# Retiming of the first weight load, the residual park, the conv-output transposes and layer norm, and a row-split of the last block's add and store

A Trainium2 kernel in raw Bass, reviewed for correctness before it was run.

## The reference

~~~python
import math
import jax, jax.numpy as jnp
from jax import lax
import numpy as np
D_MODEL = 2048
BATCH = 1
SEQ = 256
DEPTH = 2
HEAD_DIM = 128
N_HEADS = 8
N_KV_HEADS = 2
IDX_HEADS = 16
IDX_DIM = 64
MAX_TOPK = 256
Q_BLOCK = 128
CONV_CH = 512
CONV_WIDTH = 31
MEM_LEN = 256
MEM_HEADS = 4
FFN_DIM = 4 * D_MODEL
ROPE_THETA = 500000.0
ROT_FRACTION = 4
N_BRANCH = 3
EPS = 1e-6
ATTN_DIM = N_HEADS * HEAD_DIM
KV_DIM = N_KV_HEADS * HEAD_DIM
MEM_DIM = MEM_HEADS * HEAD_DIM
SPLITS = (ATTN_DIM, KV_DIM, KV_DIM, IDX_HEADS * IDX_DIM, IDX_DIM, IDX_HEADS,
          2 * CONV_CH, MEM_DIM, N_BRANCH * D_MODEL)
N_IN = sum(SPLITS)
kernel_name = "hybrid_dsa_conformer_memory_gated_block"
def rms_norm(x, g):
    xf = x.astype(jnp.float32)
    y = xf * lax.rsqrt(jnp.mean(xf * xf, axis=-1, keepdims=True) + EPS)
    return (y * g.astype(jnp.float32)).astype(x.dtype)
def layer_norm(x, g, b):
    xf = x.astype(jnp.float32)
    mu = jnp.mean(xf, axis=-1, keepdims=True)
    var = jnp.mean(jnp.square(xf - mu), axis=-1, keepdims=True)
    y = (xf - mu) * lax.rsqrt(var + EPS)
    return (y * g.astype(jnp.float32) + b.astype(jnp.float32)).astype(x.dtype)
def rope_tables(positions, rot_dim):
    half = rot_dim // 2
    inv_freq = ROPE_THETA ** (-jnp.arange(half, dtype=jnp.float32) * 2.0 / rot_dim)
    ang = positions.astype(jnp.float32)[..., None] * inv_freq
    return jnp.cos(ang)[:, :, None, :], jnp.sin(ang)[:, :, None, :]
def apply_partial_rope(t, cos, sin):
    half = cos.shape[-1]
    rot = 2 * half
    tf = t.astype(jnp.float32)
    t1, t2, tp = tf[..., :half], tf[..., half:rot], tf[..., rot:]
    out = jnp.concatenate([t1 * cos - t2 * sin, t2 * cos + t1 * sin, tp], axis=-1)
    return out.astype(t.dtype)
def dsa_sparse_attention(q, k, v, iq, ik, iw):
    B, S = q.shape[0], q.shape[1]
    topk = min(MAX_TOPK, S // 4)
    nb = S // Q_BLOCK
    group = N_HEADS // N_KV_HEADS
    scale = HEAD_DIM ** -0.5
    idx_scale = (IDX_DIM ** -0.5) * (IDX_HEADS ** -0.5)
    key_pos = jnp.arange(S, dtype=jnp.int32)
    starts = jnp.arange(nb, dtype=jnp.int32) * Q_BLOCK
    gather = jax.vmap(lambda t, i: t[i])
    def to_blocks(t):
        return t.reshape((B, nb, Q_BLOCK) + t.shape[2:]).swapaxes(0, 1)
    def block(args):
        qb, iqb, iwb, t0 = args
        s_idx = jnp.einsum('bqhd,bsd->bqhs', iqb, ik).astype(jnp.float32)
        index = jnp.einsum('bqh,bqhs->bqs', iwb.astype(jnp.float32),
                           jax.nn.relu(s_idx)) * idx_scale
        q_pos = t0 + jnp.arange(Q_BLOCK, dtype=jnp.int32)
        causal = key_pos[None, :] <= q_pos[:, None]
        index = jnp.where(causal[None], index, -jnp.inf)
        sel_val, sel_idx = lax.top_k(index, topk)
        valid = jnp.isfinite(sel_val)
        k_sel = gather(k, sel_idx)
        v_sel = gather(v, sel_idx)
        qg = qb.reshape(B, Q_BLOCK, N_KV_HEADS, group, HEAD_DIM)
        logits = jnp.einsum('bqkgd,bqnkd->bqkgn', qg, k_sel).astype(jnp.float32) * scale
        logits = jnp.where(valid[:, :, None, None, :], logits, -jnp.inf)
        p = jax.nn.softmax(logits, axis=-1).astype(v.dtype)
        o = jnp.einsum('bqkgn,bqnkd->bqkgd', p, v_sel)
        return o.reshape(B, Q_BLOCK, N_HEADS * HEAD_DIM)
    out = lax.map(block, (to_blocks(q), to_blocks(iq), to_blocks(iw), starts))
    return out.swapaxes(0, 1).reshape(B, S, N_HEADS * HEAD_DIM)
def memory_cross_attention(q, mk, mv):
    B, S = q.shape[0], q.shape[1]
    logits = jnp.einsum('bshd,bmhd->bhsm', q, mk).astype(jnp.float32) * (HEAD_DIM ** -0.5)
    p = jax.nn.softmax(logits, axis=-1).astype(mv.dtype)
    o = jnp.einsum('bhsm,bmhd->bshd', p, mv)
    return o.reshape(B, S, MEM_HEADS * HEAD_DIM)
def conformer_conv(glu_in, conv_in_b, conv_w, conv_b, ln_g, ln_b):
    a, gte = jnp.split(glu_in + conv_in_b, 2, axis=-1)
    u = a * jax.nn.sigmoid(gte)
    y = lax.conv_general_dilated(
        u, conv_w[:, None, :].astype(u.dtype), window_strides=(1,),
        padding=[(CONV_WIDTH - 1, 0)],
        dimension_numbers=('NWC', 'WIO', 'NWC'),
        feature_group_count=CONV_CH) + conv_b
    y = layer_norm(y, ln_g, ln_b)
    return jax.nn.silu(y)
def setup_inputs(seed: int = 0) -> dict:
    key = jax.random.key(seed)
    ks = jax.random.split(key, 32)
    def nrm(k, shape, fan_in, extra=1.0):
        return jax.random.normal(k, shape, jnp.float32) * (fan_in ** -0.5) * extra
    def gain(k, shape):
        return 1.0 + 0.1 * jax.random.normal(k, shape, jnp.float32)
    def bias(k, shape):
        return 0.02 * jax.random.normal(k, shape, jnp.float32)
    res_scale = (2 * DEPTH) ** -0.5
    x = jax.random.normal(ks[0], (BATCH, SEQ, D_MODEL), jnp.float32)
    mem = jax.random.normal(ks[1], (BATCH, MEM_LEN, D_MODEL), jnp.float32)
    offsets = jax.random.randint(ks[2], (BATCH, 1), 0, 1024, dtype=jnp.int32)
    positions = offsets + jnp.arange(SEQ, dtype=jnp.int32)[None, :]
    return {
        "x": x,
        "mem": mem,
        "positions": positions,
        "norm1_g": gain(ks[3], (DEPTH, D_MODEL)),
        "w_in": nrm(ks[4], (DEPTH, D_MODEL, N_IN), D_MODEL),
        "q_norm_g": gain(ks[5], (DEPTH, HEAD_DIM)),
        "k_norm_g": gain(ks[6], (DEPTH, HEAD_DIM)),
        "mem_norm_g": gain(ks[7], (DEPTH, D_MODEL)),
        "w_mem_kv": nrm(ks[8], (DEPTH, D_MODEL, 2 * MEM_DIM), D_MODEL),
        "mq_norm_g": gain(ks[9], (DEPTH, HEAD_DIM)),
        "mk_norm_g": gain(ks[10], (DEPTH, HEAD_DIM)),
        "conv_in_b": bias(ks[11], (DEPTH, 2 * CONV_CH)),
        "conv_w": nrm(ks[12], (DEPTH, CONV_WIDTH, CONV_CH), CONV_WIDTH),
        "conv_b": bias(ks[13], (DEPTH, CONV_CH)),
        "conv_ln_g": gain(ks[14], (DEPTH, CONV_CH)),
        "conv_ln_b": bias(ks[15], (DEPTH, CONV_CH)),
        "gate_b": bias(ks[16], (DEPTH, N_BRANCH * D_MODEL)),
        "w_attn_o": nrm(ks[17], (DEPTH, ATTN_DIM, D_MODEL), ATTN_DIM),
        "w_mem_o": nrm(ks[18], (DEPTH, MEM_DIM, D_MODEL), MEM_DIM),
        "w_conv_o": nrm(ks[19], (DEPTH, CONV_CH, D_MODEL), CONV_CH),
        "conv_o_b": bias(ks[20], (DEPTH, D_MODEL)),
        "w_out": nrm(ks[21], (DEPTH, D_MODEL, D_MODEL), D_MODEL, res_scale),
        "norm2_g": gain(ks[22], (DEPTH, D_MODEL)),
        "w_up": nrm(ks[23], (DEPTH, D_MODEL, FFN_DIM), D_MODEL),
        "w_down": nrm(ks[24], (DEPTH, FFN_DIM, D_MODEL), FFN_DIM, res_scale),
    }
def reference(x, mem, positions, norm1_g, w_in, q_norm_g, k_norm_g, mem_norm_g,
              w_mem_kv, mq_norm_g, mk_norm_g, conv_in_b, conv_w, conv_b,
              conv_ln_g, conv_ln_b, gate_b, w_attn_o, w_mem_o, w_conv_o,
              conv_o_b, w_out, norm2_g, w_up, w_down):
    B, S, _ = x.shape
    M = mem.shape[1]
    cos_h, sin_h = rope_tables(positions, HEAD_DIM // ROT_FRACTION)
    cos_i, sin_i = rope_tables(positions, IDX_DIM // ROT_FRACTION)
    bounds = np.cumsum(SPLITS)[:-1].tolist()
    for l in range(DEPTH):
        h = rms_norm(x, norm1_g[l])
        proj = h @ w_in[l]
        q, k, v, iq, ik, iw, glu_in, mq, gates = jnp.split(proj, bounds, axis=-1)
        q = apply_partial_rope(rms_norm(q.reshape(B, S, N_HEADS, HEAD_DIM), q_norm_g[l]), cos_h, sin_h)
        k = apply_partial_rope(rms_norm(k.reshape(B, S, N_KV_HEADS, HEAD_DIM), k_norm_g[l]), cos_h, sin_h)
        v = v.reshape(B, S, N_KV_HEADS, HEAD_DIM)
        iq = apply_partial_rope(iq.reshape(B, S, IDX_HEADS, IDX_DIM), cos_i, sin_i)
        ik = apply_partial_rope(ik[:, :, None, :], cos_i, sin_i)[:, :, 0, :]
        y_attn = dsa_sparse_attention(q, k, v, iq, ik, iw) @ w_attn_o[l]
        m = rms_norm(mem, mem_norm_g[l])
        mkv = (m @ w_mem_kv[l]).reshape(B, M, 2, MEM_HEADS, HEAD_DIM)
        mk = rms_norm(mkv[:, :, 0], mk_norm_g[l])
        mv = mkv[:, :, 1]
        mq = rms_norm(mq.reshape(B, S, MEM_HEADS, HEAD_DIM), mq_norm_g[l])
        y_mem = memory_cross_attention(mq, mk, mv) @ w_mem_o[l]
        y_conv = conformer_conv(glu_in, conv_in_b[l], conv_w[l], conv_b[l],
                                conv_ln_g[l], conv_ln_b[l]) @ w_conv_o[l] + conv_o_b[l]
        g = jax.nn.sigmoid(gates + gate_b[l]).reshape(B, S, N_BRANCH, D_MODEL)
        merged = g[:, :, 0] * y_attn + g[:, :, 1] * y_mem + g[:, :, 2] * y_conv
        x = x + merged @ w_out[l]
        h2 = rms_norm(x, norm2_g[l])
        x = x + jnp.square(jax.nn.relu(h2 @ w_up[l])) @ w_down[l]
    return x
_drawn_inputs = setup_inputs
def setup_inputs(seed=0):
    import zlib
    import numpy as np
    out = dict(_drawn_inputs(seed))
    spreads = {}
    factors = {'q_norm_g': 6.547,
     'k_norm_g': 6.44,
     'mem_norm_g': 8.0,
     'mq_norm_g': 8.0,
     'mk_norm_g': 8.0,
     'conv_in_b': 8.0,
     'conv_b': 5.302,
     'conv_ln_b': 8.0,
     'gate_b': 8.0,
     'conv_o_b': 7.017}
    for name, (base, spread) in spreads.items():
        noise = np.random.default_rng([zlib.crc32(name.encode()), seed]).standard_normal(out[name].shape)
        drawn = base * np.exp(spread * noise) if base else spread * noise
        out[name] = __import__('jax').numpy.asarray(drawn.astype(out[name].dtype))
    for name, factor in factors.items():
        out[name] = (out[name] * factor).astype(out[name].dtype)
    return out
~~~

## The kernel before

This version passed the check below.

Parts that the change does not touch are left out, as marked.

~~~python
from contextlib import ExitStack
import numpy as np
import concourse.bass as bass
from concourse import mybir
F32 = mybir.dt.float32
F32R = mybir.dt.float32r
I32 = mybir.dt.int32
ALU = mybir.AluOpType
ACT = mybir.ActivationFunctionType
AX_X = mybir.AxisListType.X
P = 128
LAYERS = 2
SEQ = 256
T = SEQ // P
D = 2048
KT = D // P
HEAD = 128
HEADS, KV_HEADS, MEM_HEADS = 8, 2, 4
IDX_HEADS, IDX_DIM = 16, 64
TOPK = 64
CONV = 512
TAPS = 31
FFN = 4 * D
EPS = 1e-6
COL = 512
CB = D // COL
IDX_SCALE = float(IDX_DIM) ** -0.5 * float(IDX_HEADS) ** -0.5
# ... lines 28 to 36 left out
IKW = IDX_DIM + IDX_HEADS
FRONT = 11
UNITS = 8
UP_GROUPS = 8
CHUNKS = 4
(G_GLUA, G_GLUG, G_IQ0, G_IKW, G_IQ1, G_MK, G_MV, G_MQ, G_KV, G_Q0, G_Q1) = range(FRONT)
PAIR = {g: 1 - i % 2 for i, g in enumerate(
    (G_GLUA, G_GLUG, G_IQ0, G_IQ1, G_MK, G_MV, G_MQ, G_KV, G_Q0, G_Q1))}
FRONT_CHUNKS = []
# ... lines 46 to 50 left out
FRONT_UNITS = [(g, 2 * c + i) for g, c in FRONT_CHUNKS for i in range(2)]
LAST = {g: n for n, (g, u) in enumerate(FRONT_UNITS) if u == UNITS - 1}
GROUPS = FRONT + 4 * CB + CB + 2 * FFN // COL
HALF_A, HALF_I = HEAD // 4 // 2, IDX_DIM // 4 // 2
THETA = 500000.0
TWO_PI = 6.283185307179586
PI_1 = 6.28125
PI_2 = 0.0019340515136718750
PI_3 = TWO_PI - PI_1 - PI_2
ROUND = 1.5 * 2.0 ** 23
PI_MAX = 3.1415925
UNSEEN = -(2.0 ** 127)
TAKEN = -1.5 * 2.0 ** 127
BIG = 1e30
NORM_FILL = [2, 3]
UP_NORM_FILL = 1
MEM_FILL = [[28, 29, 32, 33], [17, 20, 24, 25]]
MEM_ORDER = [1, 0]
TAPS_FILL = 10
IKW_FILL = [36, 37]
IK_FILL = 44
IQ_FILL = [[41, 42], [48, 49]]
INDEX_PAIR_AT = [49, 50, 51, 52, 54, 55, 56, 57]
SEEN = [slice(SEQ, SEQ + P), slice(0, SEQ)]
SEEN_KEYS = SEQ + P
CONV_IN_FILL = [21, 22]
MK_FILL = [57, 58]
MQ_FILL = [73, 74]
K_FILL = [81, 82]
Q_FILL = [[88, 89], [95, 97]]
CONV_OUT_FILL = [93, 95]
CONV_ROW_FILL = [108, 109]
HEAD_AT = [77, 80, 83, 86, 91, 93, 95, 97, 99, 101, 103, 105]
TOPK_AT = 62
TAP_AT = [27 + 2 * k for k in range(TAPS)]
def front_fills(l):
    f = [(TAPS_FILL, "taps", 0, 0), (IK_FILL, "ik", 0, 0)]
    f += [(n, "ikw", t, 0) for t, n in enumerate(IKW_FILL)]
    if l == 0:
        f += [(2 * b - 2, "norm", b, t) for b in range(1, CB) for t in range(T)]
    else:
        f += [(n, "norm", CB - 1, t) for t, n in enumerate(NORM_FILL)]
    f += [(n, "k", h, 0) for h, n in enumerate(K_FILL)]
    f += [(MEM_FILL[t][i], "mem", t, i) for t in range(T) for i in range(KT // 4)]
    f += [(IQ_FILL[h][t], "iq", h, t) for h in range(2) for t in range(T)]
    f += [(n, "conv_in", t, 0) for t, n in enumerate(CONV_IN_FILL)]
# ... lines 97 to 104 left out
FILLS = [front_fills(l) for l in range(LAYERS)]
EMPTY_AFTER = 4
WARM, WARM_ON = 18, 6
def taken_at(f, l):
    return f[0] + (2 if l == 0 and f[1] == "norm" else EMPTY_AFTER)
def fills_until(name, l):
    return [f[1:] for f in FILLS[l]].index(name) + 1
IKW_TAKEN, IQ_TAKEN = 35, [33, 43]
X_SQUARES, X_MEAN = 5, 6
SQUARED_RSTD_AT = 20
FIRST_SQUARES, FIRST_MEAN, FIRST_TURNS = [3, 5, 7, 8], 10, 9
MEM_SQUARES, MEM_SCALED, MEM_MEAN = [12, 14], [13, 15], 16
GLU_A_TAKEN, GLU_G_TAKEN, GLU_TANH = 12, 19, 20
ROWS_TAKEN = [52, 68, 76, 83, 91]
MV_TAKEN = 60
MASK_FREE = 62
LN_STATS, LN_APPLY, Y_TANH = 99, 100, 103
GATE_TAKEN, GATE_TANH = [12, 20, 27], [13, 21, 28]
X_BLOCK_DONE = [12 + 8 * b for b in range(CB - 1)]
BIAS_AT = 8
FRONT_DMAS = 7
FREQ_A = [float(np.float32(THETA) ** (np.float32(-2.0 * i) / np.float32(2 * HALF_A))) for i in range(HALF_A)]
FREQ_I = [float(np.float32(THETA) ** (np.float32(-2.0 * i) / np.float32(2 * HALF_I))) for i in range(HALF_I)]
A_LAYER = {"group": GROUPS, "unit": GROUPS * UNITS, "acc0": 43, "acc1": 43, "fill": 80, "tp0": 40, "tp1": 40,
           "tp_hi": 46, "score": 20, "sc0": 15, "sc1": 14, "squared": 24, "x_new": 20,
           "dve_step": 84, "pool_step": 47, "gain_in": 48, "mem_in0": 16, "mem_in1": 16, "front_in": 16 * FRONT_DMAS,
           "ln_in": 32, "bias_in": 32 * CB, "parked": 32, "x_back": 16, "mean_ready": 3, "rstd_ready": 3,
           "scaled": 10, "ik_here": 2, "ikwT_here": 1, "ik_turned": 1, "iq_turned": 2,
           "relu_ready": IDX_HEADS // 2, "relu_used": IDX_HEADS // 2, "causal_done": 2, "chosen": 1,
           "glu_here": 1, "glu_tanh": 1, "glu_done": 1, "pad_ready": 1, "conv_tap": TAPS, "conv_added": TAPS - 1,
           "ln_stat": 1,
           "ln_root": 1, "ln_done": 1, "ln_scaled": 1, "y_tanh_ready": 1, "swish_done": 1, "rows_here": 5,
# ... lines 137 to 139 left out
class Place:
    def __init__(self, names):
# ... lines 142 to 144 left out
        self.counted = set()
    def now(self, name):
        return self.n[name]
    def next(self, name, by=1):
# ... lines 149 to 164 left out
def build(nc, x, mem, positions, norm1_g, w_in, q_norm_g, k_norm_g, mem_norm_g, w_mem_kv, mq_norm_g,
# ... lines 166 to 168 left out
    with ctx:
        kb = 1024
        base = (nc.sbuf_base + 31) // 32 * 32
        ctx.enter_context(nc.sbuf_tensor("arena", [P, nc.sbuf_usable_end - base - 64], mybir.dt.uint8))
# ... lines 173 to 185 left out
        B = 96 * kb
# ... lines 187 to 193 left out
        X = 128 * kb
# ... lines 195 to 202 left out
        S = 144 * kb
        W = S + 6 * kb
# ... lines 205 to 252 left out
        NF = HALF_A + HALF_I
# ... lines 254 to 278 left out
        ROWS = [(G_MK, mk_tok[:, :, :, :], MEM_HEADS), (G_MQ, mq_tok[:, :, :, :], MEM_HEADS),
                (G_KV, kv_tok[:, :, :, :], KV_HEADS),
                (G_Q0, q_tok[:, :, 0:4], 4), (G_Q1, q_tok[:, :, 4:8], 4)]
        acc = ctx.enter_context(nc.psum_tensor("acc", [P, 2, T, COL], F32))
        tp = ctx.enter_context(nc.psum_tensor("tp", [P, 2, 4, P], F32))
        sc = ctx.enter_context(nc.psum_tensor("sc", [P, 2, T, SEQ], F32))
        sc_seen = sc[:, :, :, :].rearrange("p a t s -> p a (t s)")
        p_seen = attn_pT[:, :, :, :].rearrange("p a k s -> p a (k s)")
        x_park = nc.dram_tensor("x_park", (T, P, D), F32, kind="Internal").ap()
        def sem(name):
            return ctx.enter_context(nc.semaphore(name))
# ... lines 290 to 302 left out
        ready = sem("ready")
        waited = sem("waited")
        x_in = [sem(f"x_in{b}") for b in range(CB)]
        first_rest = sem("first_rest")
        first_gain = [sem(f"first_gain{b}") for b in range(CB)]
        pos_in = sem("pos_in")
        ikwT_here = sem("ikwT_here")
        gain_in = sem("gain_in")
        mem_in = [sem(f"mem_in{t}") for t in range(T)]
        front_in = sem("front_in")
        ln_in = sem("ln_in")
        bias_in = sem("bias_in")
        parked = sem("parked")
        x_back = sem("x_back")
        out_done = sem("out_done")
        squared = sem("squared")
        mean_ready = sem("mean_ready")
        rstd_ready = sem("rstd_ready")
        scaled = sem("scaled")
        ik_here = sem("ik_here")
        ik_turned = sem("ik_turned")
        iq_turned = sem("iq_turned")
        relu_ready = sem("relu_ready")
        relu_used = sem("relu_used")
        causal_done = sem("causal_done")
        chosen = sem("chosen")
        glu_here = sem("glu_here")
        glu_tanh = sem("glu_tanh")
        glu_done = sem("glu_done")
        pad_ready = sem("pad_ready")
        conv_tap = sem("conv_tap")
# ... lines 334 to 356 left out
        NAMES = ["group", "unit", "acc0", "acc1", "fill", "tp0", "tp1", "tp_hi", "score", "sc0", "sc1",
# ... lines 358 to 393 left out
        FRONT_SRC = {
# ... lines 395 to 403 left out
        def _(sp):
            here = Place(["unit"])
            def load(c, source):
                sp.wait_ge(lo_ready, here.next("unit", 2))
                sp.sem_inc(waited, 1)
                sp.dma_start(raw[:, c, :, 0:source.shape[-1]], source).then_inc(landed[c], 16)
            def load_up(c, source):
                sp.wait_ge(lo_ready, here.next("unit", 2))
                sp.sem_inc(waited, 1)
                sp.dma_start(raw[:, c].rearrange("p k (a n) -> p (k a) n", a=2), source).then_inc(landed[c], 16)
            for l in range(LAYERS):
                for q, (g, c) in enumerate(FRONT_CHUNKS):
                    view, c0, w = FRONT_SRC[g]
                    if l == 0 and q < CB:
                        cols = slice(q * COL, (q + 1) * COL)
                        if q == 1:
                            sp.wait_ge(first_gain[0], 16)
                            sp.sem_inc(waited, 1)
                        if q > 1:
                            sp.wait_ge(landed[q - 2], 16)
                            sp.sem_inc(waited, 1)
                        sp.dma_start(gain[:, cols], rows(norm1_g[0, cols])).then_inc(first_gain[q], 16)
                        sp.dma_start(x_tok[:, :, cols], x_rows[:, :, cols]).then_inc(x_in[q], 16)
                    if l == 0 and q == 0:
                        sp.wait_ge(lo_ready, here.next("unit", 2))
                        sp.sem_inc(waited, 1)
                        for half, there in enumerate((landed[0], first_rest)):
                            ks = slice(2 * half, 2 * half + 2)
                            sp.dma_start(raw[:, 0, ks, 0:w], view[l, c, :, ks, c0:c0 + w]).then_inc(there, 16)
                        continue
                    load(q % CHUNKS, view[l, c, :, :, c0:c0 + w])
                for cb in range(CB):
                    for i in range(3):
                        for c in range(CHUNKS):
                            load(c, v_in[l, c, :, :, bass.ds(GATE0 + i * D + cb * COL, COL)])
                    load(0, v_co[l, 0, :, :, bass.ds(cb * COL, COL)])
                    load(1, v_mo[l, 0, :, :, bass.ds(cb * COL, COL)])
                    load(2, v_ao[l, 0, :, :, bass.ds(cb * COL, COL)])
                    load(3, v_ao[l, 1, :, :, bass.ds(cb * COL, COL)])
                for b in range(CB):
                    for c in range(CHUNKS):
                        load(c, v_out[l, c, :, :, b * COL:(b + 1) * COL])
                for qu in range(FFN // D):
                    for g in range(UP_GROUPS):
                        for c in range(2):
                            load_up(2 * (g % 2) + c, v_up[l, c, :, :, bass.ds(qu * D + g * SEQ, SEQ)])
                    for b in range(CB):
                        for c in range(CHUNKS):
                            load(c, v_down[l, qu, c, :, :, b * COL:(b + 1) * COL])
            for b in range(CB):
                cols = slice(b * COL, (b + 1) * COL)
                sp.wait_ge(x_new, LAYERS * (CB + CB * FFN // D) - CB + b + 1)
                sp.dma_start(out_tokens.rearrange("t p d -> p t d")[:, :, cols], x_tok[:, :, cols]).then_inc(out_done, 16)
            sp.wait_ge(out_done, 16 * CB)
        @block.tensor
        def _(pe):
            here = Place(NAMES)
            pe.sem_inc(unit_done, 4)
            for s in (*acc_free, *tp_free, *sc_free):
                pe.sem_inc(s, 1)
            pe.wait_ge(ready, 1)
            def unit(u, a_hi, a_lo, kts, w, pair, first, last):
                if first:
                    pe.wait_ge(acc_free[pair], here.next(f"acc{pair}"))
                pe.wait_ge(lo_ready, here.next("unit") + 8)
                for dk, kt in enumerate(kts):
                    for t in range(T):
                        o = acc[:, pair, t, 0:w]
                        a1, a2 = a_hi[:, kt, t * P:(t + 1) * P], a_lo[:, kt, t * P:(t + 1) * P]
                        w1, w2 = hi[:, u % 4, dk, 0:w], lo[:, u % 4, dk, 0:w]
                        pe.matmul(o, a1, w1, start=first and dk == 0, stop=False)
                        pe.matmul(o, a1, w2, start=False, stop=False)
                        mm = pe.matmul(o, a2, w1, start=False, stop=last and dk == 1)
                mm.then_inc(unit_done, 1)
            def up_unit(s, u, pair):
                if u == 0:
                    pe.wait_ge(acc_free[pair], here.next(f"acc{pair}"))
                pe.wait_ge(lo_ready, here.next("unit") + 8)
                for k in range(4):
                    kt = 4 * u + k
                    for j in range(2):
                        row, c = divmod(k * SEQ + j * P, COL)
                        w1, w2 = hi[:, s % 4, row, c:c + P], lo[:, s % 4, row, c:c + P]
                        first, last = kt == 0, kt == KT - 1
                        pe.matmul(acc[:, pair, j, :], w1, hT[:, :, kt, :], start=first, stop=last, skip_group_check=True)
                        mm = pe.matmul(acc[:, pair, j, 0:SEQ], w2, hT_hi[:, kt], start=False, stop=last,
                                       skip_group_check=True)
                mm.then_inc(unit_done, 1)
            def fill(name, tiles):
                b = here.fill(name)
                pe.wait_ge(tp_free[b], here.now(f"tp{b}"))
                if tiles[0].shape[0] < P:
                    pe.sem_inc(waited, 1)
                for i, tile in enumerate(tiles):
                    k, m = tile.shape
                    mm = pe.transpose(tp[0:m, b, i, 0:k], tile, ident[0:k, 0:k])
                mm.then_inc(tp_full, 1)
            def emptied(*names):
                for name in names:
                    b, value = here.emptied(name)
                    pe.wait_ge(tp_free[b], value)
            def emptied_before(n):
                for i in range(n):
                    b = (here.bank + i) % 2
                    pe.wait_ge(tp_free[b], here.now(f"tp{b}") + 1)
            def norm_fill(b, t):
                if t == 0:
                    pe.wait_ge(scaled, here.next("scaled"))
                fill(("norm", b, t), [xg[:, b % 2, t, k * P:(k + 1) * P] for k in range(4)])
            def norm_fills(m):
                for b, n in enumerate(X_BLOCK_DONE):
                    if m - n + 2 in range(T):
                        norm_fill(b, m - n + 2)
            def ikw_unit(s, u, first, last):
                if first:
                    pe.wait_ge(sc_free[0], here.next("sc0"))
                pe.wait_ge(lo_ready, here.next("unit") + 8)
                for dk in range(2):
                    kt = 2 * u + dk
# ... lines 523 to 526 left out
                    mm = pe.matmul(o, w1, hT_lo[:, kt], start=False, stop=last and dk == 1)
                mm.then_inc(unit_done, 1)
            def scores(bank, j):
                h = j - MEM_HEADS
                pe.wait_ge(sc_free[bank], here.next(f"sc{bank}"))
                for t in (1, 0):
# ... lines 533 to 536 left out
                    else:
                        mm = pe.matmul(sc_seen[:, bank, SEEN[t]], qT[:, h, cols], kT[:, h // 4, 0:(t + 1) * P],
                                       start=(t == 1), stop=(t == 0), skip_group_check=True)
                mm.then_inc(sc_full, 1)
            def index_pair(j):
                for a in range(2):
                    pe.wait_ge(sc_free[a], here.next(f"sc{a}"))
                for t in (1, 0):
                    for a in range(2):
                        half = slice(a * IDX_DIM, (a + 1) * IDX_DIM)
                        mm = pe.matmul(sc_seen[:, a, SEEN[t]], iqT[half, j, t * P:(t + 1) * P], ikT[half, 0:(t + 1) * P],
                                       start=(t == 1), stop=(t == 0), skip_group_check=True)
                mm.then_inc(sc_full, 1)
            def head_output(j):
                emptied(("p", j, 0))
                b = here.fill(("o", j, 0))
                pe.wait_ge(tp_free[b], here.now(f"tp{b}"))
                o = tp[:, b, 0:2, :].rearrange("p a d -> p (a d)")
                for kt in range(T):
                    if j < MEM_HEADS:
                        mm = pe.matmul(o, mv_tok[:, kt, j], mem_pT[:, j % 2, kt, :], start=(kt == 0), stop=(kt == T - 1))
                    else:
                        v = kv_tok[:, kt, KV_HEADS + (j - MEM_HEADS) // (HEADS // KV_HEADS)]
                        mm = pe.matmul(o[:, kt * P:SEQ], v, p_seen[:, j % 2, (P, 0)[kt]:(SEEN_KEYS, P)[kt]],
                                       start=(kt == 0), stop=(kt == T - 1), skip_group_check=True)
                mm.then_inc(tp_full, 1)
            def side(n, l):
                for _, what, i, j in [f for f in FILLS[l] if f[0] == n]:
                    name = (what, i, j)
                    if what == "taps":
                        pe.wait_ge(front_in, here.next("front_in", 16 * FRONT_DMAS))
                        pe.sem_inc(waited, 1)
                        fill(name, [tap_rows[:, c * P:(c + 1) * P] for c in range(CONV // P)])
                    elif what == "norm":
# ... lines 571 to 662 left out
            def merged_fill(t):
                if t == 0:
                    pe.wait_ge(merged_ready, here.next("merged_ready"))
                if t in range(T):
                    fill(("merged", t), [merged[:, t, k * P:(k + 1) * P] for k in range(4)])
            def mlp(first, last):
                for m in range(8 * UNITS):
                    g, u = divmod(m, UNITS)
# ... lines 671 to 722 left out
        def _(act):
# ... lines 724 to 745 left out
            def square_sum(source, sums):
                if here.now("squared"):
                    act.wait_ge(squared, here.now("squared"))
                here.next("squared")
                act.activation(sc[:, 1].rearrange("p t s -> p (t s)"), source, ACT.Square,
# ... lines 751 to 775 left out
            def block_done(e):
                act.wait_ge(unit_done, origin[0] + e + 5)
            def side(n, l):
                for _, what, i, j in [f for f in FILLS[l] if taken_at(f, l) == n]:
# ... lines 780 to 819 left out
                    elif what == "o":
                        o = moT_hi[:, i] if i < MEM_HEADS else oT_hi[:, i - MEM_HEADS]
                        if i == 0:
                            act.wait_ge(conv_added, here.now("conv_added"))
                        take_high(name, o.rearrange("p (t s) -> p t s", t=T), n=2)
                if n == X_SQUARES and l > 0:
# ... lines 826 to 839 left out
                for i, g in enumerate((G_IQ0, G_IQ1)):
                    if n == IQ_TAKEN[i]:
                        if i == 0:
                            act.wait_ge(parked, here.next("parked", 32))
                            act.wait_ge(rstd_ready, here.next("rstd_ready"))
                        block_done(LAST[g])
# ... lines 846 to 899 left out
                if n - 5 in HEAD_AT:
# ... lines 901 to 907 left out
                    if j < MEM_HEADS:
                        act.wait_ge(exps, here.now("exps"))
                        act.sem_inc(sc_free[j % 2], 1)
                if n - 7 in HEAD_AT:
# ... lines 912 to 916 left out
                if n == Y_TANH:
                    act.wait_ge(ln_scaled, here.next("ln_scaled"))
                    act.activation(y_tanh[:, :, :], y_tok[:, :, :], ACT.Tanh, scale=0.5).then_inc(y_tanh_ready, 1)
            def merged_take(t, cols):
                if t in range(T):
                    act.wait_ge(tp_full, here.next("fill"))
# ... lines 923 to 937 left out
            def x_squares(b):
                act.wait_ge(scaled, here.next("scaled"))
                for t in range(T):
                    square_sum(x_tok[:, t, b * COL:(b + 1) * COL], sq_sum[:, t, b:b + 1])
            def mlp(first, last):
                for m in range(8 * UNITS):
                    split(m % UNITS, COL)
# ... lines 945 to 949 left out
                        here.next("rstd_ready")
                    g, r = divmod(m - 8, 4)
                    if r == 0 and g in range(UP_GROUPS):
                        block_done(4 * g + 3)
                        if g >= 2:
                            act.wait_ge(up_square, here.now("up_square") - 1)
                        act.activation(up_half[:, g % 2], acc[:, (1, 0)[g % 2], :, SEQ:2 * SEQ], ACT.Copy
                                       ).then_inc(up_half_here, 1)
                    g, r = divmod(m - 10, 4)
                    if r == 0 and g in range(UP_GROUPS):
                        act.wait_ge(up_square, here.next("up_square"))
                        act.activation(bT_hi[:, 2 * g:2 * g + 2], up_sum[:, g % 2], ACT.Copy).then_inc(hid_hi, 1)
                    if last:
                        x_side(m - CB * UNITS)
            origin = [0]
            for t in range(T):
                take_norm(0, t)
            for l in range(LAYERS):
                origin[0] = here.now("unit")
                for n in range(FRONT * UNITS):
                    split(n % UNITS, width_of(FRONT_UNITS[n][0]))
                    side(n, l)
                merge(True, 0, l)
                for c in range(1, CB):
                    merge(False, c, l)
                for m in range(CB * UNITS):
                    split(m % UNITS, COL)
                    merged_take(m - 7, slice(KT - 4, KT))
                    x_side(m)
                here.next("score", MEM_HEADS + HEADS)
                for qu in range(FFN // D):
# ... lines 981 to 984 left out
        def _(dve):
# ... lines 986 to 990 left out
            def settle(back=0):
                dve.wait_ge(dve_step, here.now("dve_step") - back)
            def link(ins):
                step(ins)
                settle()
            def alone():
                dve.sem_inc(waited, 1)
            def split(u, w):
                dve.wait_ge(hi_ready, here.next("unit"))
                dve.tensor_tensor(lo[:, u % 4, :, 0:w], raw[:, u // 2, 2 * (u % 2):2 * (u % 2) + 2, 0:w],
                                  hi[:, u % 4, :, 0:w].bitcast(F32), ALU.subtract).then_inc(lo_ready, 1)
            def take_low(name, dst, src, n=4, scale=None):
                b = here.fill(name)
                dve.wait_ge(tp_hi, here.next("tp_hi"))
# ... lines 1005 to 1010 left out
            def means(kind, sums):
                dve.wait_ge(squared, here.next("squared", T * CB))
                link(dve.tensor_reduce(mean_sq[:, kind], sums[:, :, :], AX_X, ALU.add))
                dve.tensor_scalar(mean_sq[:, kind], mean_sq[:, kind], 1.0 / D, EPS, ALU.mult,
                                  ALU.add).then_inc(mean_ready, 1)
            def take_norm(b, t):
                here.next("fill")
# ... lines 1018 to 1031 left out
            def block_done(e):
                dve.wait_ge(unit_done, origin[0] + e + 5)
            def conv_add(k):
                dve.wait_ge(conv_tap, here.next("conv_tap", 2 if k == 1 else 1))
                if k > 1:
                    dve.wait_ge(conv_added, here.now("conv_added"))
                dve.tensor_tensor(conv_acc[:, :, :], conv_acc[:, :, :], tap_part[:, k % 2], ALU.add
                                  ).then_inc(conv_added, 1)
# ... lines 1040 to 1052 left out
            def head(j, l):
# ... lines 1054 to 1057 left out
                else:
# ... lines 1059 to 1062 left out
                    dve.tensor_tensor(head_rows(j), sc_seen[:, j % 2, 0:SEEN_KEYS], mask[:, :], ALU.add
                                      ).then_inc(sc_free[j % 2], 1)
                    dve.wait_ge(sc_free[j % 2], here.now(f"sc{j % 2}") + 1)
                    for t in range(T):
                        ins = dve.tensor_reduce(neg_max[:, j % 4, t:t + 1], head_row(j, t), AX_X, ALU.max, negate=True)
                ins.then_inc(logits, 1)
            def side(n, l):
# ... lines 1070 to 1089 left out
                if n in MEM_SCALED:
# ... lines 1091 to 1094 left out
                    if l == 0:
                        dve.wait_ge(squared, here.now("squared") + CB * (MEM_SCALED.index(n) + 1))
                    dve.tensor_tensor(mem_rows[t][:, :], mem_rows[t][:, :], gain[:, :], ALU.mult).then_inc(scaled, 1)
                if n == MEM_MEAN and l == 0:
# ... lines 1099 to 1149 left out
                if n - T in ROWS_TAKEN:
# ... lines 1151 to 1159 left out
                    dve.tensor_scalar(head_sum[:, 0:T * heads], head_sum[:, 0:T * heads], one, eps,
                                      ALU.mult, ALU.add).then_inc(head_mean, 1)
                    if k == len(ROWS) - 1:
                        here.next("rows_ready")
# ... lines 1164 to 1169 left out
                if n == LN_STATS:
# ... lines 1171 to 1178 left out
                    settle()
                    dve.tensor_scalar(ln_rstd[:, :], mean_var[:, :, 1], EPS, None, ALU.add).then_inc(ln_stat, 1)
                if n == LN_APPLY:
                    dve.wait_ge(ln_root, here.next("ln_root"))
# ... lines 1183 to 1190 left out
            def attention_merge(e):
                block_done(e)
                link(dve.scalar_tensor_tensor(gates[:, 0], gates[:, 0], 1.0, acc[:, 0], ALU.add, ALU.mult))
                dve.sem_inc(acc_free[0], 1)
                dve.tensor_tensor(merged[:, :, :], merged[:, :, :], gates[:, 0], ALU.add).then_inc(merged_ready, 1)
            def merged_low(t, cols):
                if t in range(T):
                    c = slice(t * P, (t + 1) * P)
                    here.next("fill")
                    take_low(("merged", t), bT_lo[:, cols, c], bT_hi[:, cols, c], scale=0.5)
            def merge(first, c, l):
                for m in range(4 * UNITS):
# ... lines 1203 to 1221 left out
                    if m == 29:
                        block_done(start + 25)
                        dve.tensor_tensor(merged[:, :, :], acc[:, 0], over(conv_bias[:, :], 1, T),
                                          ALU.add).then_inc(bias_used, 1)
                        dve.wait_ge(bias_used, here.next("bias_used"))
                        dve.sem_inc(acc_free[0], 1)
# ... lines 1228 to 1232 left out
                    if m == 31:
                        link(dve.scalar_tensor_tensor(merged[:, :, :], gates[:, 2], 1.0, merged[:, :, :], ALU.add,
                                                      ALU.mult))
                        link(dve.tensor_tensor(merged[:, :, :], merged[:, :, :], gates[:, 1], ALU.add))
            def add_block(b, pair, e, scaled_by=None):
                block_done(e)
                xb = x_tok[:, :, b * COL:(b + 1) * COL]
                if scaled_by is None:
                    dve.tensor_tensor(xb, acc[:, pair], xb, ALU.add).then_inc(x_new, 1)
                else:
                    for t in range(T):
                        ins = dve.scalar_tensor_tensor(xb[:, t], acc[:, pair, t], scaled_by[:, t:t + 1], xb[:, t],
                                                       ALU.mult, ALU.add)
                    ins.then_inc(x_new, 1)
                dve.wait_ge(x_new, here.next("x_new"))
                dve.sem_inc(acc_free[pair], 1)
            def mlp(first, last, l):
                for m in range(8 * UNITS):
                    split(m % UNITS, COL)
# ... lines 1252 to 1267 left out
                    if r == 0 and g in range(UP_GROUPS):
                        pair = (1, 0)[g % 2]
                        dve.wait_ge(up_half_here, here.next("up_half_here"))
                        if g >= 2:
                            dve.wait_ge(hid_ready, here.now("hid_ready"))
                        link(dve.tensor_tensor(up_sum[:, g % 2], acc[:, pair, :, 0:SEQ], up_half[:, g % 2], ALU.add))
                        dve.sem_inc(acc_free[pair], 1)
# ... lines 1275 to 1332 left out
                for m in range(CB * UNITS):
                    split(m % UNITS, COL)
                    merged_low(m - 7, slice(KT - 4, KT))
                    if m == 4:
                        attention_merge(-1)
                    if m in X_BLOCK_DONE:
                        b = X_BLOCK_DONE.index(m)
                        if b == 0:
                            dve.wait_ge(x_back, here.next("x_back", 16))
                        add_block(b, (1, 0)[b % 2], 8 * b + 7)
                    x_side(m)
                for qu in range(FFN // D):
                    origin[0] = here.now("unit")
                    mlp(qu == 0, qu == FFN // D - 1 and l < LAYERS - 1, l)
                here.layer_done()
            origin[0] = here.now("unit")
            add_block(CB - 1, 0, -1, squared_rstd)
        @block.gpsimd
        def _(pool):
            here = Place(NAMES)
            def link(ins):
                ins.then_inc(pool_step, 1)
                pool.wait_ge(pool_step, here.next("pool_step"))
                alone()
            def alone():
                pool.sem_inc(waited, 1)
            def rotate(rows_, half, f0):
                heads = rows_.shape[2]
                a, b = rows_[:, :, :, 0:half], rows_[:, :, :, half:2 * half]
                cs, sn = (over(tab[:, :, f0:f0 + half], 2, heads) for tab in (cos, sin))
                bs, as_ = (rope_tmp[:, i, 0:T * heads * half].rearrange("p (t h d) -> p t h d", t=T, h=heads)
                           for i in range(2))
                link(pool.tensor_tensor(bs, b, sn, ALU.mult))
                link(pool.tensor_tensor(as_, a, sn, ALU.mult))
                link(pool.tensor_tensor(a, a, cs, ALU.mult))
                link(pool.tensor_tensor(b, b, cs, ALU.mult))
                link(pool.tensor_tensor(a, a, bs, ALU.subtract))
                return pool.tensor_tensor(b, b, as_, ALU.add)
            def root(kind):
                pool.wait_ge(mean_ready, here.next("mean_ready"))
                pool.tensor_tensor(rstd[:, kind], mean_sq[:, kind], minus_half[:, 0:T],
                                   ALU.pow).then_inc(rstd_ready, 1)
            def side(n, l):
                if n == MEM_MEAN + 1 and l == 0:
                    root(1)
                if n == IKW_FILL[-1] + EMPTY_AFTER:
                    pool.wait_ge(ik_here, here.next("ik_here", T))
                    alone()
                    link(pool.tensor_scalar(iw[:, :, :], ikw_tok[:, :, IDX_DIM:IKW], IDX_SCALE, None, ALU.mult))
                    link(rotate(ikw_tok[:, :, 0:IDX_DIM].unsqueeze(2), HALF_I, HALF_A))
                    pool.tensor_copy(ik_twice[:, :, :, :], over(ikw_tok[:, :, 0:IDX_DIM], 2, 2)
                                     ).then_inc(ik_turned, 1)
                if n in IQ_TAKEN:
                    i = IQ_TAKEN.index(n)
                    pair = PAIR[(G_IQ0, G_IQ1)[i]]
                    pool.wait_ge(acc_free[pair], here.now(f"acc{pair}") + 3)
                    alone()
                    if l == 0 and i == 0:
                        pool.wait_ge(act_step, 2)
                        alone()
                    rotate(iq_tok[:, :, 8 * i:8 * i + 8], HALF_I, HALF_A).then_inc(iq_turned, 1)
# ... lines 1394 to 1424 left out
                if n == MASK_FREE:
                    pool.wait_ge(relu_used, here.now("relu_used"))
                    alone()
                    pool.dma_start(ln_g[:, :], rows(conv_ln_g[l])).then_inc(ln_in, 16)
# ... lines 1429 to 1433 left out
                if n == LN_APPLY:
# ... lines 1435 to 1437 left out
                    pool.tensor_tensor(y_tok[:, :, :], y_tok[:, :, :], over(ln_b[:, :], 1, T),
                                       ALU.add).then_inc(ln_scaled, 1)
            def biases(l, c):
                alone()
# ... lines 1442 to 1459 left out
            for l in range(LAYERS):
# ... lines 1461 to 1465 left out
                pool.dma_start(tap_rows[0:TAPS, :], conv_w[l]).then_inc(front_in, 16)
                pool.dma_start(tap_rows[TAPS:TAPS + 1, :], conv_b[l].unsqueeze(0)).then_inc(front_in, 16)
                pool.dma_start(glu_b[:, :, :], rows(v_glu_b[l])).then_inc(front_in, 16)
                for i, g in enumerate((q_norm_g, k_norm_g, mq_norm_g, mk_norm_g)):
                    pool.dma_start(head_gain[:, i], rows(g[l])).then_inc(front_in, 16)
                pool.wait_ge(squared, here.now("squared") + T * CB)
                alone()
                if l > 0:
                    pool.dma_start(wide_2[:, :], mem_tokens[1]).then_inc(mem_in[1], 16)
                pool.wait_ge(scaled, here.next("scaled"))
                alone()
                pool.dma_start(gain[:, :], rows(mem_norm_g[l])).then_inc(gain_in, 16)
                pool.wait_ge(tp_full, here.now("fill") + fills_until(("norm", CB - 1, T - 1), l))
                alone()
                pool.dma_start(wide[:, :], mem_tokens[0]).then_inc(mem_in[0], 16)
                for t in range(T):
                    pool.dma_start(x_park[t], x_tok[:, t]).then_inc(parked, 16)
                pool.memset(uT[:, :, 0:TAPS - 1], 0.0).then_inc(pad_ready, 1)
                root(0)
                for n in range(FRONT * UNITS):
                    side(n, l)
                for m in range(4 * UNITS):
                    side(FRONT * UNITS + m, l)
                    if m == BIAS_AT:
                        pool.wait_ge(rows_ready, here.next("rows_ready", len(ROWS)))
                        pool.wait_ge(tp_full, here.now("fill") + fills_until(("conv_out", T - 1, 0), l))
                        biases(l, 0)
                for c in range(1, CB):
                    pool.wait_ge(bias_used, here.next("bias_used"))
                    biases(l, c * COL)
                    here.next("fill", T)
                here.next("bias_used")
                pool.wait_ge(parked, here.next("parked", 32))
                pool.wait_ge(swish_done, here.next("swish_done"))
                alone()
                pool.dma_start(x_tok[:, :, :], x_park.rearrange("t p d -> p t d")).then_inc(x_back, 16)
                pool.wait_ge(tp_full, here.next("fill", len(FILLS[l]) + T))
                alone()
# ... lines 1504 to 1512 left out
INPUTS = ["x", "mem", "positions", "norm1_g", "w_in", "q_norm_g", "k_norm_g", "mem_norm_g", "w_mem_kv", "mq_norm_g",
          "mk_norm_g", "conv_in_b", "conv_w", "conv_b", "conv_ln_g", "conv_ln_b", "gate_b", "w_attn_o", "w_mem_o",
          "w_conv_o", "conv_o_b", "w_out", "norm2_g", "w_up", "w_down"]
def kernel(**inputs):
# ... lines 1517 to 1522 left out
    for name in INPUTS:
        a = _np.ascontiguousarray(inputs[name])
        arrays[f"in_{name}"] = a
        args.append(nc.dram_tensor(f"in_{name}", a.shape, _mybir.dt.from_np(a.dtype), kind="ExternalInput").ap())
    out = nc.dram_tensor("out", (1, SEQ, D), _mybir.dt.from_np(_np.dtype("float32")), kind="ExternalOutput").ap()
# ... lines 1528 to 1531 left out
~~~

## The change

The change shortens the start and the tail of the kernel. The first weight chunk is issued from the scalar queue, so it no longer queues behind the gain and x loads on sync. The residual is parked to DRAM only after 17 front units, and the conv transposes and layer-norm steps move one unit later. At the end, the last matmul unit finishes row block 0 first, so its add and its store overlap the matmuls of row block 1.

~~~diff
--- before.py
+++ after.py
@@ -66,8 +66,9 @@
 UP_NORM_FILL = 1
 MEM_FILL = [[28, 29, 32, 33], [17, 20, 24, 25]]
 MEM_ORDER = [1, 0]
 TAPS_FILL = 10
+PARK_AT = 17
 IKW_FILL = [36, 37]
 IK_FILL = 44
 IQ_FILL = [[41, 42], [48, 49]]
 INDEX_PAIR_AT = [49, 50, 51, 52, 54, 55, 56, 57]
@@ -77,9 +78,9 @@
 MK_FILL = [57, 58]
 MQ_FILL = [73, 74]
 K_FILL = [81, 82]
 Q_FILL = [[88, 89], [95, 97]]
-CONV_OUT_FILL = [93, 95]
+CONV_OUT_FILL = [94, 96]
 CONV_ROW_FILL = [108, 109]
 HEAD_AT = [77, 80, 83, 86, 91, 93, 95, 97, 99, 101, 103, 105]
 TOPK_AT = 62
 TAP_AT = [27 + 2 * k for k in range(TAPS)]
@@ -117,9 +118,9 @@
 GLU_A_TAKEN, GLU_G_TAKEN, GLU_TANH = 12, 19, 20
 ROWS_TAKEN = [52, 68, 76, 83, 91]
 MV_TAKEN = 60
 MASK_FREE = 62
-LN_STATS, LN_APPLY, Y_TANH = 99, 100, 103
+LN_STATS, LN_APPLY, Y_TANH = 100, 101, 104
 GATE_TAKEN, GATE_TANH = [12, 20, 27], [13, 21, 28]
 X_BLOCK_DONE = [12 + 8 * b for b in range(CB - 1)]
 BIAS_AT = 8
 FRONT_DMAS = 7
@@ -314,8 +315,9 @@
         bias_in = sem("bias_in")
         parked = sem("parked")
         x_back = sem("x_back")
         out_done = sem("out_done")
+        rows_summed = sem("rows_summed")
         squared = sem("squared")
         mean_ready = sem("mean_ready")
         rstd_ready = sem("rstd_ready")
         scaled = sem("scaled")
@@ -424,13 +426,9 @@
                             sp.sem_inc(waited, 1)
                         sp.dma_start(gain[:, cols], rows(norm1_g[0, cols])).then_inc(first_gain[q], 16)
                         sp.dma_start(x_tok[:, :, cols], x_rows[:, :, cols]).then_inc(x_in[q], 16)
                     if l == 0 and q == 0:
-                        sp.wait_ge(lo_ready, here.next("unit", 2))
-                        sp.sem_inc(waited, 1)
-                        for half, there in enumerate((landed[0], first_rest)):
-                            ks = slice(2 * half, 2 * half + 2)
-                            sp.dma_start(raw[:, 0, ks, 0:w], view[l, c, :, ks, c0:c0 + w]).then_inc(there, 16)
+                        here.next("unit", 2)
                         continue
                     load(q % CHUNKS, view[l, c, :, :, c0:c0 + w])
                 for cb in range(CB):
                     for i in range(3):
@@ -451,11 +449,16 @@
                         for c in range(CHUNKS):
                             load(c, v_down[l, qu, c, :, :, b * COL:(b + 1) * COL])
             for b in range(CB):
                 cols = slice(b * COL, (b + 1) * COL)
-                sp.wait_ge(x_new, LAYERS * (CB + CB * FFN // D) - CB + b + 1)
-                sp.dma_start(out_tokens.rearrange("t p d -> p t d")[:, :, cols], x_tok[:, :, cols]).then_inc(out_done, 16)
-            sp.wait_ge(out_done, 16 * CB)
+                for t in range(T) if b == CB - 1 else (None,):
+                    rows_ = slice(0, T) if t is None else slice(t, t + 1)
+                    sp.wait_ge(x_new, LAYERS * (CB + CB * FFN // D) - CB + b + 1 + (t or 0))
+                    sp.dma_start(out_tokens.rearrange("t p d -> p t d")[:, rows_, cols], x_tok[:, rows_, cols]
+                                 ).then_inc(out_done, 16)
+            sp.wait_ge(out_done, 16 * (CB + T - 1))
+        ORDER = [(dk, t) for dk in range(2) for t in range(T)]
+        ORDER_BY_ROWS = [(dk, t) for t in range(T) for dk in range(2)]
         @block.tensor
         def _(pe):
             here = Place(NAMES)
             pe.sem_inc(unit_done, 4)
@@ -465,16 +468,19 @@
             def unit(u, a_hi, a_lo, kts, w, pair, first, last):
                 if first:
                     pe.wait_ge(acc_free[pair], here.next(f"acc{pair}"))
                 pe.wait_ge(lo_ready, here.next("unit") + 8)
-                for dk, kt in enumerate(kts):
-                    for t in range(T):
-                        o = acc[:, pair, t, 0:w]
-                        a1, a2 = a_hi[:, kt, t * P:(t + 1) * P], a_lo[:, kt, t * P:(t + 1) * P]
-                        w1, w2 = hi[:, u % 4, dk, 0:w], lo[:, u % 4, dk, 0:w]
-                        pe.matmul(o, a1, w1, start=first and dk == 0, stop=False)
-                        pe.matmul(o, a1, w2, start=False, stop=False)
-                        mm = pe.matmul(o, a2, w1, start=False, stop=last and dk == 1)
+                rows_first = u == UNITS - 1 and here.now("unit") == LAYERS * GROUPS * UNITS
+                for dk, t in ORDER_BY_ROWS if rows_first else ORDER:
+                    kt = kts[dk]
+                    o = acc[:, pair, t, 0:w]
+                    a1, a2 = a_hi[:, kt, t * P:(t + 1) * P], a_lo[:, kt, t * P:(t + 1) * P]
+                    w1, w2 = hi[:, u % 4, dk, 0:w], lo[:, u % 4, dk, 0:w]
+                    pe.matmul(o, a1, w1, start=first and dk == 0, stop=False)
+                    pe.matmul(o, a1, w2, start=False, stop=False)
+                    mm = pe.matmul(o, a2, w1, start=False, stop=last and dk == 1)
+                    if rows_first and dk == 1 and t == 0:
+                        mm.then_inc(rows_summed, 1)
                 mm.then_inc(unit_done, 1)
             def up_unit(s, u, pair):
                 if u == 0:
                     pe.wait_ge(acc_free[pair], here.next(f"acc{pair}"))
@@ -961,8 +967,12 @@
                         act.activation(bT_hi[:, 2 * g:2 * g + 2], up_sum[:, g % 2], ACT.Copy).then_inc(hid_hi, 1)
                     if last:
                         x_side(m - CB * UNITS)
             origin = [0]
+            view, c0, w = FRONT_SRC[FRONT_CHUNKS[0][0]]
+            for half, there in enumerate((landed[0], first_rest)):
+                ks = slice(2 * half, 2 * half + 2)
+                act.dma_start(raw[:, 0, ks, 0:w], view[0, 0, :, ks, c0:c0 + w]).then_inc(there, 16)
             for t in range(T):
                 take_norm(0, t)
             for l in range(LAYERS):
                 origin[0] = here.now("unit")
@@ -1344,10 +1354,16 @@
                 for qu in range(FFN // D):
                     origin[0] = here.now("unit")
                     mlp(qu == 0, qu == FFN // D - 1 and l < LAYERS - 1, l)
                 here.layer_done()
-            origin[0] = here.now("unit")
-            add_block(CB - 1, 0, -1, squared_rstd)
+            xb = x_tok[:, :, (CB - 1) * COL:CB * COL]
+            for t in range(T):
+                if t == 0:
+                    dve.wait_ge(rows_summed, 1)
+                else:
+                    dve.wait_ge(unit_done, here.now("unit") + 4)
+                dve.scalar_tensor_tensor(xb[:, t], acc[:, 0, t], squared_rstd[:, t:t + 1], xb[:, t],
+                                         ALU.mult, ALU.add).then_inc(x_new, 1)
         @block.gpsimd
         def _(pool):
             here = Place(NAMES)
             def link(ins):
@@ -1374,8 +1390,13 @@
                                    ALU.pow).then_inc(rstd_ready, 1)
             def side(n, l):
                 if n == MEM_MEAN + 1 and l == 0:
                     root(1)
+                if n == PARK_AT:
+                    pool.wait_ge(unit_done, l * GROUPS * UNITS + 4 + PARK_AT)
+                    alone()
+                    for t in range(T):
+                        pool.dma_start(x_park[t], x_tok[:, t]).then_inc(parked, 16)
                 if n == IKW_FILL[-1] + EMPTY_AFTER:
                     pool.wait_ge(ik_here, here.next("ik_here", T))
                     alone()
                     link(pool.tensor_scalar(iw[:, :, :], ikw_tok[:, :, IDX_DIM:IKW], IDX_SCALE, None, ALU.mult))
@@ -1477,10 +1498,8 @@
                 pool.dma_start(gain[:, :], rows(mem_norm_g[l])).then_inc(gain_in, 16)
                 pool.wait_ge(tp_full, here.now("fill") + fills_until(("norm", CB - 1, T - 1), l))
                 alone()
                 pool.dma_start(wide[:, :], mem_tokens[0]).then_inc(mem_in[0], 16)
-                for t in range(T):
-                    pool.dma_start(x_park[t], x_tok[:, t]).then_inc(parked, 16)
                 pool.memset(uT[:, :, 0:TAPS - 1], 0.0).then_inc(pad_ready, 1)
                 root(0)
                 for n in range(FRONT * UNITS):
                     side(n, l)
~~~

## The check

The check is the build for the chip, then a run in the instruction-level simulator with its race detector on. The run must end, and the outputs must be finite and agree with the reference within bounds. The ways it can end:

A. it passes
B. a data race: two accesses to the same memory (SBUF, PSUM or DRAM) that nothing orders, a PSUM bank conflict among them
C. a semaphore race: a wait that different increments can meet, or an increment or clear that is not ordered with a wait and can change what the wait sees
D. deadlock or hang: instructions wait on each other for ever, whether the build finds the cycle, the simulator stops, or the run times out
E. NaN or inf turns up in an output or on the way
F. wrong values: finite, but they differ from the reference by more than the check allows
G. a read of memory that was never written or still holds another tile's data, or an access out of bounds
H. the build refuses the kernel: no space, an operand or instruction that the hardware rules do not allow, or a check of the builder such as low-precision accumulation
I. the chip stops the program with an error

## The review, before the run

**Conv retiming (least trusted).** `CONV_OUT_FILL` becomes `[94, 96]`. Takes follow at `f[0] + EMPTY_AFTER`, so 98 and 100, and `LN_STATS` = 100 keeps its old relation to the second take (95 + 4 = 99 before). `LN_APPLY` and `Y_TANH` shift with it.
- PE waits for `swish_done` no earlier than fill 108. With four hi/lo slots ACT and DVE can then reach about step 111, which leaves room after 104.
- `fills_until(("conv_out", T - 1, 0), l)` is computed from the list, so the bias wait follows the move.
- Doubtful place: the two `tp` banks. The "p" and "o" fill steps are in lines not shown. If both fall on step 96, three fills share that step, and the third needs the first emptied at ACT step 100.
- ACT step 100 needs unit 96 done. That is a deadlock only if PE runs `side(96)` before unit 96.
- The layer-0 norm fills at `2 * b - 2`, needed by unit `2 * b`, suggest that `side` follows the unit. In that case the cost is a stall.

**Park move.** The pool still waits for the last norm fill before `wide`, so x_tok is complete in both layers when the park is issued.
- The new wait is `l * GROUPS * UNITS + 4 + PARK_AT`: 21 in layer 0 and 525 in layer 1. With PE's initial 4 it means units 0 to 16 are done.
- Only PE increments `unit_done`, and it is never cleared.
- In the shown code, units 0 to 16 need nothing from the pool after `root(0)`. At step 17 `root(1)` precedes the wait and depends on DVE step 16.
- The overwrite of x_tok by iq is still held by ACT's `act.wait_ge(parked, here.next("parked", 32))` at step 33. That step needs only unit 29 done, so no cycle forms.
- Any other early compute write to that region already needed the park to be known complete, because issuing a DMA never proved that its read had finished.
- `x_back` still waits for `parked`. Two DMAs per layer give 32.

**First weight load on ACT.** The destination `raw[:, 0]` has no earlier user in the shown code.
- `here.next("unit", 2)` keeps SP's counts at 4, 6, 8, then 10.
- SP refills chunk 0 only at `lo_ready` ≥ 10, after both units have been split. Those splits follow ACT's waits on `landed[0]` and `first_rest`. So the increments of `landed[0]` from two queues are ordered.
- SP's `landed[0]` wait at q = 2 is met by ACT's DMA, which no visible wait holds back.
- The hard-coded chunk 0 matches `FRONT_CHUNKS[0]` if that list starts at chunk 0, as it should.

**Row-split tail, PE.** Units per layer are 63 × 8 = 504, so `here.now("unit")` equals 1008 at the last unit only.
- The guard also needs u = 7 there, which fits `divmod(m, UNITS)`.
- `ORDER_BY_ROWS` keeps dk 0 before dk 1 within each bank. `start` is false, and `stop` falls on each bank's last matmul.
- `rows_summed` and `unit_done` are attached to different matmuls.
- `acc[:, 0, 0]` and `acc[:, 0, 1]` are separate 2 KiB banks. DVE reading the first while PE writes the second is therefore not the collision that the Trainium skill's PSUM page describes.

**Row-split tail, DVE and SP.** DVE waits for `rows_summed` ≥ 1, then `unit_done` ≥ 1008 + 4, which is exactly PE's total.
- `x_new` stands at 39 before the tail and reaches 40 and 41. SP waits for 37, 38, 39, 40 and 41.
- Both increments come from in-order DVE instructions, and the two rows are disjoint bytes.
- There are five stores, and the final wait is 16 * (4 + 2 - 1) = 80.
- Dropping the last `acc_free` increment is harmless, because no later unit waits for it.

**Other checks.** Per-bank accumulation order is unchanged, so values should match. `kts[dk]` needs an indexable pair. The new locals in ACT and DVE shadow nothing visible.

Chances: A 76%, B 6%, C 3%, D 10%, E 1%, F 2%, G 1%, H 1%, I 0%.

Forecast: A

## The result

The version passed the check. It also gave the right result on a Trainium2 chip.

## Which parts matter

Each of these was run through the same check:

- the change without its part at lines 455 to 476 (from `sp.wait_ge(x_new, LAYERS * (CB + CB * FFN // D) - CB + b + 1)`) of the kernel before: deadlocked ("DeadlockException: Deadlock detected! / simulate(): machine quiescent with 7 timeline(s) still parked — deadlock: /   core 0 I-1667: parked on SemWait { wait: SyncWait { sync_type: semaphore, id: 176, ant_name: Some("x_new"), wait_mode: sem_ge_imm, wait_value: Some(40), wait_reg: None }, receive_overhead_ns: 0 }")
- the change without its part at lines 965 to 1349 (from `for t in range(T):`) of the kernel before: deadlocked ("DeadlockException: Deadlock detected! / simulate(): machine quiescent with 30 timeline(s) still parked — deadlock: /   core 0 I-147: parked on SemWait { wait: SyncWait { sync_type: semaphore, id: 100, ant_name: Some("landed0"), wait_mode: sem_ge_imm, wait_value: Some(16), wait_reg: None }, receive_overhead_ns: 0 }")

## Why

**First weight load.** At q = 0 SP still issues the gain and x loads, but for the weight chunk it now only runs `here.next("unit", 2)` and `continue`. ACT issues the two halves before its `take_norm` loop, into `landed[0]` and `first_rest`.

In SP's code order, `sp.wait_ge(landed[q - 2], 16)` at q = 2 precedes the next load of chunk 0 at q = 4. So only ACT's transfer can meet that wait. The run without lines 965 to 1349 removes it, and the tool reports a park on `landed0` with `wait_value: Some(16)`. Its message does not name the engine. That run stops at the start, so it says nothing of the DVE tail it also restored.

The kept `here.next` makes SP's waits on `lo_ready` go on as 4, 6, 8, 10. At 10 both units of chunk 0 have been split, which orders the refill behind the first load. This takes `lo_ready` to start at 8, as PE's `here.next("unit") + 8` implies. Dropping the `here.next` would let SP refill one chunk too early (not run). If ACT's `split`, whose body is not shown, waits for `landed[0]`, issuing ACT's DMA after the first split would make ACT wait for its own later transfer (not run).

**Row-split tail.** One layer is 63 × 8 = 504 units. `unit` calls `here.next("unit")` before `rows_first` is computed, so the guard is true at count 1008 only. The pass supports this: without the increment DVE could not end.

The new order is (0,0), (1,0), (0,1), (1,1) in (dk, t). `rows_summed` sits on row block 0's last matmul and `unit_done` on row block 1's. DVE waits for `rows_summed` at 1, then for `unit_done` at 1012. `acc[:, 0, 0]` and `acc[:, 0, 1]` hold 512 fp32 each, one 2 KiB bank each, so DVE's read and PE's writes can overlap in time but not in a bank.

`x_new` is 39 before the tail and then goes to 40 and 41. SP waits for 37, 38, 39, 40 and 41, and `out_done` ends at 16 × 5 = 80. Each of the last two stores reads only its own rows; a first store of both rows would have raced with DVE's second add (not run).

The run without lines 455 to 476 shows the pairing. In DVE's code, `dve.wait_ge(rows_summed, 1)` stands before both `x_new` increments. In SP's code, the wait for 40 stands after the first three stores. With PE's increment gone, DVE stops first and `x_new` stays at 39. SP parks at `wait_value: Some(40)`, as the tool prints. It is a missing increment, not a cycle.

**Park.** The pool waits for `unit_done` at 21, or 525 in layer 1, so units 0 to 16 are done. ACT's `act.wait_ge(parked, here.next("parked", 32))` comes at step 33, well after those units have been split. A `PARK_AT` late enough to need a unit behind that ACT wait would close a cycle (not run).

**Conv and layer norm.** The fill steps and the three layer-norm steps all moved by one, and `fills_until` is computed from the list, so the counts follow.

**Not settled.** No run leaves out the park move or the conv move. The bank use at step 96 rests on the pass alone, and no timing is shown.

## On a chip

The version also gave the right result on a Trainium2 chip, so for that run the simulator's verdict is confirmed. The Trainium skill's PSUM page says that two engines on one bank and quadrant at once raise an error; by the code, the tail keeps DVE and PE in different banks. Whether the start and the tail became faster on the chip rests on nothing shown.

## The review in hindsight

The forecast was right. What decided it was counting both ends of each new handoff: "`x_new` stands at 39 before the tail and reaches 40 and 41. SP waits for 37, 38, 39, 40 and 41", and "SP's `landed[0]` wait at q = 2 is met by ACT's DMA". The parked waits printed for the two runs with a part left out are on exactly these semaphores, at 40 and at 16.

The count 1008 for the row-first guard was also worked out, and the pass needs that increment to happen.

The place it trusted least, a supposed three fills on step 96, ended on an inference: "In that case the cost is a stall". That inference came from where the layer-0 norm fills stand. The pass agrees with it, but no run shows whether a stall occurs. The 10% for a deadlock was fair, since the fill steps that would settle it are in lines left out.

## What to carry to other kernels

When a transfer or a handoff moves to another engine, check the removed producer and the new one as a pair: both runs with one side left out ended in a deadlock on a wait that nothing could meet. If the old place also advanced a counter, as `here.next("unit", 2)` does, check that the counter still advances. When a store or an add is split in two, recount every increment and every wait to the final total. Check too that the two halves lie in separate PSUM banks, or at least in different quadrants, if one is read while the other is still being written.
